# A change to a kernel

A Trainium2 kernel in Tile. Each change is traced through the code before it is run; then its result is given, and at the end why.

## The inputs

From the reference program:

~~~python
D_MODEL = 1024
BATCH = 1
SEQ = 256
DEPTH = 4
N_MIXERS = 4
HEAD_DIM = 64
RMS_EPS = 1e-6
NEG_INF = -1e30
TINY = 1e-30
Q_BLOCK = 128
A_HEADS = D_MODEL // HEAD_DIM
A_KV_HEADS = A_HEADS // 4
A_GROUP = A_HEADS // A_KV_HEADS
A_CMP_BLOCK = 32
A_CMP_STRIDE = 16
A_CMP_HIDDEN = 4 * HEAD_DIM
A_SEL_BLOCK = 64
A_SEL_TOPK = 16
A_WINDOW = 512
A_Q_BLOCK = 64
A_FORCE_BONUS = 1e3
A_SPLITS = (A_HEADS * HEAD_DIM,) + (A_KV_HEADS * HEAD_DIM,) * 6 + (3 * A_HEADS, D_MODEL)
A_IN = sum(A_SPLITS)
B_HEADS = D_MODEL // (2 * HEAD_DIM)
B_IN = 4 * D_MODEL
C_PATTERNS = ((128, 1), (512, 4), (2048, 16))
C_GROUPS = 3
C_HEADS = 4
C_V_DIM = D_MODEL // C_HEADS
C_Q_BLOCK = 64
C_IN = 2 * C_GROUPS * C_HEADS * HEAD_DIM + 2 * D_MODEL
D_HEADS = D_MODEL // HEAD_DIM
D_IN = 4 * D_MODEL
DEPTH_2 = 1
GRID_W = 64
NA_HEADS = 8
NA_HEAD_DIM = 64
NA_WIN_ROWS_MAX = 8
NA_WIN_COLS = 16
NA_WIDTH = NA_HEADS * NA_HEAD_DIM
MLA_HEADS = 8
MLA_Q_RANK = 256
MLA_KV_RANK = 128
MLA_NOPE_DIM = 64
def setup_inputs(seed=0):
    out = dict(first_inputs(seed))
    for name, value in second_inputs(seed + 1).items():
        if name != "x":
            out[name + "_2"] = value
    return out
def setup_inputs(seed=0):
    import zlib
    import numpy as np
    out = dict(_drawn_inputs(seed))
    spreads = {}
    factors = {'a_cmp_pos_k': 3.764,
     'b_lambda': 3.749,
     'b_sub_gain': 3.378,
     'b_ada_2': 4.562,
     'g_norm1_2': 8.0,
     'w_in_2': 3.036,
     'g_na_q_2': 8.0,
     'g_na_k_2': 8.0,
     'na_rpb_2': 8.0,
     'g_q_lat_2': 8.0,
     'w_uq_2': 8.0,
     'g_kv_lat_2': 8.0,
     'w_ukv_2': 4.933,
     'g_mla_q_2': 8.0,
     'g_mla_k_2': 8.0,
     'w_proj_na_2': 4.07,
     'w_proj_mla_2': 4.943,
     'w_out_2': 3.256,
     'g_norm2_2': 32.714,
     'e_bias_2': 12.843}
    for name, (base, spread) in spreads.items():
        noise = np.random.default_rng([zlib.crc32(name.encode()), seed]).standard_normal(out[name].shape)
        drawn = base * np.exp(spread * noise) if base else spread * noise
        out[name] = jnp.asarray(drawn.astype(out[name].dtype))
    for name, factor in factors.items():
        out[name] = (out[name] * factor).astype(out[name].dtype)
    return out
~~~

## The kernel

This version passes the check below. Parts that the changes do not touch are left out, as marked.

~~~python
import math
from contextlib import ExitStack
import numpy as np
import concourse.bass as bass
import concourse.tile as tile
from concourse import mybir
from concourse._compat import with_exitstack
F32 = mybir.dt.float32
F32R = mybir.dt.float32r
I32 = mybir.dt.int32
BF16 = mybir.dt.bfloat16
AF = mybir.ActivationFunctionType
OP = mybir.AluOpType
AX = mybir.AxisListType
PSUM = bass.MemoryType.PSUM
P = 128
S = 256
D = 1024
KT = D // P
# ... lines 20 to 22 left out
E = 64
LAM_INIT = 0.8 - 0.6 * math.exp(-0.3)
EXP_SET = "natural_log_exp_and_others"
def cols_chunk(w, cols, k0=0, nk=8):
    c = w[k0 * P:(k0 + nk) * P][:, cols]
    return c.reshape(nk, P, c.shape[1]).transpose(1, 0, 2).reshape(P, -1)
def rng(a, n):
    return np.arange(a, a + n)
def chunk_table():
    t = []
    def add(name, key, cols, k0=0, nk=8):
        t.append((name, key, np.asarray(cols), k0, nk))
    def w_out(key, n):
        for half in range(2):
# ... lines 37 to 54 left out
    for key, okey in (("b_w_in", "b_w_out"), ("c_w_in", "c_w_out"), ("d_w_in", "d_w_out")):
# ... lines 56 to 77 left out
    for k0 in (0, 4):
# ... lines 79 to 81 left out
    for i in range(2):
        add("ukv", "w_ukv_2", rng(512 * i, 512), 0, 1)
    for i in range(2):
        add("pna", "w_proj_na_2", rng(512 * i, 512), 0, 4)
# ... lines 86 to 93 stand in the diff
    for c in t:
        r.append(c)
        if c[1][0] in "bcd" and ada and c[0] in "kvz":
# ... lines 97 to 118 stand in the diff
    x["w_exp"] = np.concatenate([eg.reshape(E, P, 2048), eu.reshape(E, P, 2048), ed.reshape(E, P, 2048)], axis=2)
    x["x"] = g["x"].reshape(2, P, D)
    x["pos"] = np.ascontiguousarray(g["positions_2"].reshape(2, P).T)
    def col(a):
        return a.reshape(-1, P).T
    x["cols"] = np.concatenate([
# ... lines 125 to 132 left out
        col(g["g_q_lat_2"].reshape(-1)),
        col(g["g_kv_lat_2"].reshape(-1)),
        np.tile(g["g_mla_q_2"].reshape(-1), 2)[:P].reshape(P, 1),
        np.tile(g["g_mla_k_2"].reshape(-1), 2)[:P].reshape(P, 1),
# ... lines 137 to 143 stand in the diff
    x["w2v"] = cols_chunk(wkey("a_cmp_w2_v", g), rng(0, 64), 0, 2)
    rq, cq = np.divmod(np.arange(P), 64)
    j = np.arange(-2, 4)
    ck = np.arange(64)
# ... lines 148 to 153 left out
def constants():
# ... lines 155 to 168 left out
        t.append(np.where((dc >= 0) & (n < 15), dc, big))
    t.append(np.where(p >= 31, 1.0, 0.0))
    cs = np.clip(np.arange(P) % 64 - 8, 0, 48)[:, None]
    ck = np.arange(64)[None, :]
# ... lines 173 to 178 stand in the diff
    return [float(np.float32(2.0 ** (-8.0 * (i + 1) / n))) for i in range(n)]
def pi_parts():
    parts, r = [], 2 * math.pi
    for _ in range(4):
# ... lines 183 to 187 left out
class Kernel:
    NHL = 3
    NRAW = 2
    def __init__(self, ctx, tc, ins, out, stop=None):
        self.ctx, self.tc, self.nc = ctx, tc, tc.nc
        self.ins, self.out, self.stop = ins, out, stop
        nc = self.nc
        self.const = ctx.enter_context(tc.tile_pool(name="const", bufs=1))
        self.keep = ctx.enter_context(tc.tile_pool(name="keep", bufs=1))
# ... lines 197 to 202 stand in the diff
    def acc(self):
        return self.bank("acc", 2)
    def copy(self, out, in_, eng=None):
        if eng is None:
            self.flip ^= 1
            eng = "av"[self.flip]
        if eng == "a":
            self.nc.scalar.activation(out, in_, AF.Copy)
        else:
            self.nc.vector.tensor_copy(out, in_)
    def split(self, hi, lo, src):
        self.nc.scalar.activation(hi, src, AF.Copy)
        self.nc.vector.tensor_tensor(lo, src, hi.bitcast(F32), OP.subtract)
    def rstd(self, ss, n, scale, tag):
        nc = self.nc
        v = self.sm.tile([P, 3 * n], F32, tag="rs" + tag, name="rs" + tag)
        v, r, t = v[:, :n], v[:, n:2 * n], v[:, 2 * n:3 * n]
        nc.vector.tensor_scalar(v, ss, scale, EPS, op0=OP.mult, op1=OP.add)
        nc.scalar.activation(r, v, AF.Ln)
        nc.scalar.activation(r, r, AF.Exp, scale=-0.5)
        nc.vector.tensor_mul(t, r, r)
        nc.vector.tensor_mul(t, t, v)
        nc.vector.tensor_scalar(t, t, -0.5, 1.5, op0=OP.mult, op1=OP.add)
        nc.vector.tensor_mul(t, r, t)
        return t
    def stream_init(self):
# ... lines 229 to 239 stand in the diff
            return
# ... lines 241 to 251 stand in the diff
    def stream_split(self):
        i = self.n_split
        if i >= len(CHUNKS):
            return
        name, _, cols, k0, nk = CHUNKS[i]
        n = nk * len(cols)
        raw = self.raw.pop(i)
# ... lines 259 to 262 left out
        else:
            hi = self.wp.tile([P, self.CH], F32R, tag="hi", name=f"hi{i}", bufs=self.NHL)
            lo = self.wp.tile([P, self.CH], F32R, tag="lo", name=f"lo{i}", bufs=self.NHL)
# ... lines 266 to 268 left out
    def get(self, name):
        while CHUNKS[self.n_get][0] == "ada":
            self.n_get += 1
        i = self.n_get
        assert CHUNKS[i][0] == name, (CHUNKS[i][0], name)
        while len(self.hl) < self.NHL - 1 and self.n_split < len(CHUNKS):
            self.stream_split()
        self.n_get += 1
        return self.hl.pop(i)
    def ada(self, c0, k0, w):
        nc = self.nc
        for k in range(4):
            sc = self.sc[:, k0 + k:k0 + k + 1]
            if k0 + k == 0:
                self.macc = self.modp.tile([P, 512], F32, tag="macc", name="macc", bufs=1)
                nc.vector.tensor_scalar(self.macc, w[:, k, :], sc, None, op0=OP.mult)
            else:
                nc.vector.scalar_tensor_tensor(self.macc, w[:, k, :], sc, self.macc, op0=OP.mult, op1=OP.add)
        if k0 == 0:
# ... lines 288 to 299 stand in the diff
            cs = slice(c0 // P, c0 // P + 4)
            nc.vector.tensor_tensor(self.mcol[:, cs], b[:, 0:4], self.bada_col[:, cs], OP.add)
    def proj_t(self, name, x, evac, nct=2):
        hi, lo = self.get(name)
        nk = hi.shape[1]
        for c0 in range(0, hi.shape[2] // P, 2):
            a = self.acc()
            av = a.rearrange("p (i t) -> p i t", i=2)
# ... lines 308 to 316 left out
    def proj_n(self, names, x, evac):
        a, k0 = [], 0
        for nn, name in enumerate(names):
            hi, lo = self.get(name)
            nk, n = hi.shape[1], hi.shape[2]
            for tt in range(2):
                if nn == 0:
                    a.append(self.acc())
                for k in range(nk):
                    for j, (w, u) in enumerate(((hi, 0), (hi, 1), (lo, 0))):
                        self.nc.tensor.matmul(a[tt][:, :n], x[u][:, k0 + k, tt * P:(tt + 1) * P], w[:, k, :],
                                              start=(nn == 0 and k == 0 and j == 0),
                                              stop=(nn == len(names) - 1 and k == nk - 1 and j == 2))
                    yield 3 * (n / 2.4 + 3)
                if nn == len(names) - 1:
                    evac(tt, a[tt][:, :n])
            k0 += nk
    def drain(self, *gens):
        for g in gens:
            for _ in g:
                pass
# ... lines 338 to 347 left out
        for _ in bg:
# ... lines 349 to 359 left out
    def pre_norm(self, layer):
# ... lines 361 to 364 left out
        for tt in range(2):
            ss = self.sm.tile([P, 1], F32, tag="ss", name="ss")
            sq = self.rowp.tile([P, D], BF16, tag="sq", name="sq", bufs=1)
# ... lines 368 to 372 left out
    def u_tiles(self):
        self.x = [self.keep.tile([P, KT, S], F32R, tag=f"x{i}", name=f"x{i}") for i in range(2)]
    def transpose_u(self, tt, u):
        for j in range(2):
            b = self.bank("t", 2)
            for k in range(4):
                self.nc.tensor.transpose(b[:, k * P:(k + 1) * P], u[:, (4 * j + k) * P:(4 * j + k + 1) * P], self.ident)
            d = lambda t: t[:, 4 * j:4 * j + 4, tt * P:(tt + 1) * P]
            self.split(d(self.x[0]), d(self.x[1]), b.rearrange("p (k t) -> p k t", k=4))
    def out_proj(self, gt, rms):
        def half(hf):
# ... lines 384 to 387 left out
    def post_norm_evac(self, layer):
# ... lines 389 to 392 left out
        def evac(tt, hf, a):
            if hf == 0:
                st[tt] = (self.rowp.tile([P, 512], F32, tag="y0", name="y0", bufs=2),
                          self.sm.tile([P, 2], F32, tag="ss2", name="ss2"))
            y0, ss = st[tt]
            sq = self.rowp.tile([P, D], BF16, tag="sq", name="sq", bufs=1)
# ... lines 399 to 402 left out
            s = self.sm.tile([P, 1], F32, tag="ss", name="ss")
# ... lines 404 to 411 left out
    def late_pools(self):
        self.gp = self.scope.enter_context(self.tc.tile_pool(name="gp", bufs=1))
        self.lp2 = self.lp
        self.ap_ = self.scope.enter_context(self.tc.tile_pool(name="ap", bufs=1))
    def gt_tiles(self):
        return [self.gp.tile([P, KT, S], F32R, tag=f"g{i}", name=f"g{i}") for i in range(2)]
    def neg_bias(self, src, slope, n=S):
# ... lines 419 to 429 left out
    def setup(self):
        nc, ins = self.nc, self.ins
# ... lines 432 to 435 left out
        def take(w):
            nonlocal o
            o += w
            return cst[:, o - w:o]
        self.ident = take(P)
        self.dist = take(S)
        self.pat = [take(S) for _ in range(3)]
        self.tri = take(P)
        self.neg1 = take(P)
        self.cdist = [take(16) for _ in range(2)]
# ... lines 446 to 451 stand in the diff
        o = 0
        def tk(w):
            nonlocal o
            o += w
            return col[:, o - w:o]
        self.c_col, self.bada_col, self.g1_col, self.g2_col = tk(8), tk(48), tk(8), tk(8)
# ... lines 458 to 461 left out
        self.ones = self.const.tile([P, P], F32, name="ones")
        nc.gpsimd.memset(self.ones, 1.0)
        self.sc = self.const.tile([P, 8], F32, name="sc")
# ... lines 465 to 468 left out
        for _ in range(self.NRAW):
            self.stream_dma()
    def layer_a(self):
# ... lines 472 to 480 left out
        ctx = ExitStack()
# ... lines 482 to 486 left out
        def compress(i, nm, pos):
            xt = cp.tile([P, 4, S], F32, tag="xt", name="xt")
            def evac(c0, a):
                for ct in range(2):
                    for b in range(2):
                        h = 2 * ct + b
                        src = a[b * 64:(b + 1) * 64, ct, :]
                        nc.scalar.activation(xt[0:64, h, :], src, AF.Copy)
                        nc.vector.tensor_copy(xt[64:128, h, 0:S - 1], src[:, 1:S])
            self.drain(self.proj_t(nm, self.x, evac))
            blk = cp.tile([P, 16, 60], F32, tag="blk", name="blk")
            for h in range(4):
                s0 = xt[:, h, :]
                src = bass.AP(tensor=s0.tensor, offset=s0.offset, ap=[s0.ap[0], [2, 16], [16, 15]])
# ... lines 501 to 506 left out
        def hidden(i, nm, both):
            a = self.acc()
            for half in range(2):
                hi, lo = self.get(nm)
# ... lines 511 to 518 left out
        bv = compress(1, "vc", self.posv)
        hidden(0, "w1k", bk)
        hidden(1, "w1v", bv)
        def evac_k(br):
            def f(c0, a):
                for ct in range(2):
                    for b in range(2):
                        g = 2 * ct + b
                        src = a[b * 64:(b + 1) * 64, ct, :]
# ... lines 528 to 530 left out
        self.drain(self.proj_t("ks", self.x, evac_k(0)), self.proj_t("kw", self.x, evac_k(1)))
# ... lines 532 to 536 left out
        self.drain(self.proj_n(["vs"], self.x, evac_v(0)), self.proj_n(["vw"], self.x, evac_v(1)))
# ... lines 538 to 551 left out
        src = a[:64, 0:60].rearrange("p (g n) -> p g n", g=4)
# ... lines 553 to 565 left out
        self.drain(*[self.proj_t("z", self.x, evac_z(i)) for i in range(4)])
# ... lines 567 to 626 left out
            pt = self.ap_.tile([P, 2, 2, 4, P], F32, tag="pt", name="pt", bufs=1)
# ... lines 628 to 657 left out
        self.drain(self.proj_t("q", self.x, evac_q(0)))
        y0, y1 = self.out_proj(gt, self.post_norm_evac(0))
        bg = self.chain(*[self.proj_t("q", self.x, evac_q(g)) for g in range(1, 4)])
        for g in range(4):
# ... lines 662 to 664 left out
            else:
                self.drain(fg)
        self.drain(y0, y1)
    def layer_b(self):
# ... lines 669 to 677 left out
        lt = self.lp.tile([P, 2, 64], F32, name="lt")
# ... lines 679 to 692 left out
        self.drain(*[self.proj_t("k", self.x, evac_k(i)) for i in range(4)])
        self.drain(*[self.proj_n(["v"], self.x, evac_v(i)) for i in range(4)])
        self.drain(*[self.proj_n(["z"], self.x, evac_z(i)) for i in range(4)])
        nc.scalar.preload_act_table_set(EXP_SET)
        for tt in range(2):
# ... lines 698 to 734 left out
            pt = self.ap_.tile([P, 3, P], F32, tag="pt", name="pt", bufs=2)
# ... lines 736 to 744 left out
            ob = self.ap_.tile([P, 2, P], F32, tag="ob", name="ob", bufs=2)
# ... lines 746 to 758 left out
        self.drain(self.proj_t("q", self.x, evac_q(0)))
        y0, y1 = self.out_proj(gt, self.post_norm_evac(1))
        for i in range(4):
# ... lines 762 to 764 left out
            else:
                self.drain(fg)
        self.drain(y0, y1)
    def layer_c(self):
# ... lines 769 to 774 left out
        self.drain(*[self.proj_t("k", self.x, (lambda i: lambda c0, a: self.copy(kT[:, 2 * i:2 * i + 2, :], a))(i)) for i in range(3)])
        self.drain(*[self.proj_n(["v"], self.x, (lambda i: lambda tt, a: self.copy(vn[:, tt, 256 * i:256 * i + 256], a))(i)) for i in range(4)])
        self.drain(*[self.proj_t("z", self.x, (lambda i: lambda c0, a: nc.scalar.activation(zs[:, 2 * i:2 * i + 2, :], a, AF.Silu))(i)) for i in range(4)])
# ... lines 778 to 819 left out
            pt = self.ap_.tile([P, 384], F32, tag="pt", name="pt", bufs=3)
# ... lines 821 to 833 left out
        self.drain(self.proj_t("q", self.x, evac_q(0)), self.proj_t("q", self.x, evac_q(1)))
        y0, y1 = self.out_proj(gt, self.post_norm_evac(2))
        for i in range(2):
# ... lines 837 to 839 left out
            else:
                self.drain(fg)
        self.drain(y0, y1)
    def layer_d(self):
# ... lines 844 to 847 left out
        self.drain(*[self.proj_t("k", self.x, (lambda i: lambda c0, a: self.copy(kT[:, 2 * i:2 * i + 2, :], a))(i)) for i in range(4)])
        self.drain(*[self.proj_n(["v"], self.x, (lambda i: lambda tt, a: self.copy(vn[:, tt, 256 * i:256 * i + 256], a))(i)) for i in range(4)])
        self.drain(*[self.proj_t("z", self.x, (lambda i: lambda c0, a: nc.scalar.activation(zs[:, 2 * i:2 * i + 2, :], a, AF.Silu))(i)) for i in range(4)])
# ... lines 851 to 898 left out
        self.drain(self.proj_t("q", self.x, evac_q(0)))
        y0, y1 = self.out_proj(gt, self.post_norm_evac(3))
        for i in range(4):
# ... lines 902 to 904 left out
            else:
                self.drain(fg)
        self.drain(y0, y1)
# ... lines 908 to 931 left out
        half = self.const.tile([P, 1], F32, name="half")
# ... lines 933 to 935 left out
        nc.scalar.activation(self.cos, n, AF.Sin, scale=-1.0, bias=half)
    def mod_norm(self, gain, i):
        nc = self.nc
        shift = self.mcol[:, 24 * i:24 * i + 8]
        g = self.sm.tile([P, 8], F32, tag="mg", name="mg")
        nc.vector.scalar_tensor_tensor(g, self.mcol[:, 24 * i + 8:24 * i + 16], 1.0, gain, op0=OP.add, op1=OP.mult)
        self.u_tiles()
        for tt in range(2):
            ss = self.sm.tile([P, 1], F32, tag="ss", name="ss")
            sq = self.rowp.tile([P, D], BF16, tag="sq", name="sq", bufs=1)
            nc.scalar.activation(sq, self.h[:, tt, :], AF.Square, accum_out=ss)
            r = self.rstd(ss, 1, 1.0 / D, "p")
            u = self.rowp.tile([P, D], F32, tag="scr", name="scr", bufs=1)
            nc.vector.tensor_scalar(u, self.h[:, tt, :], r, None, op0=OP.mult)
            for j in range(2):
                b = self.bank("t", 2)
                f = self.rowp.tile([P, 4, P], F32, tag="mf", name="mf", bufs=2)
                for k in range(4):
                    kk = 4 * j + k
                    nc.tensor.transpose(b[:, k * P:(k + 1) * P], u[:, kk * P:(kk + 1) * P], self.ident)
                for k in range(4):
                    kk = 4 * j + k
                    nc.vector.tensor_scalar(f[:, k], b[:, k * P:(k + 1) * P], g[:, kk:kk + 1], shift[:, kk:kk + 1],
                                            op0=OP.mult, op1=OP.add)
                d = lambda t: t[:, 4 * j:4 * j + 4, tt * P:(tt + 1) * P]
                self.split(d(self.x[0]), d(self.x[1]), f)
    def head_norm(self, x, n, dim, tag):
        nc = self.nc
        sq = self.ap_.tile([P, n, dim], F32, tag="hsq", name="hsq", bufs=1)
        nc.scalar.activation(sq, x, AF.Square)
        ss = self.sm.tile([P, n], F32, tag="hss" + tag, name="hss")
# ... lines 967 to 973 left out
        x1, x2 = x[:, :, 0:16], x[:, :, 16:32]
# ... lines 975 to 981 left out
    def block_2(self):
        nc = self.nc
        self.mod_norm(self.g1_col, 0)
        sg = self.lp.tile([P, 16, S], F32, name="sg")
        yn = [self.lp.tile([P, 4, S], F32R, name=f"yn{i}") for i in range(2)]
        ym = [self.lp.tile([P, 4, S], F32R, name=f"ym{i}") for i in range(2)]
        scope = ExitStack()
        self.lp2 = scope.enter_context(self.tc.tile_pool(name="na", bufs=1))
        self.ap_ = scope.enter_context(self.tc.tile_pool(name="nap", bufs=1))
# ... lines 991 to 999 left out
        self.drain(*[self.proj_t("gate", self.x, evac_g(i)) for i in range(8)])
# ... lines 1001 to 1015 left out
        for i in range(2):
            self.drain(self.proj_n(["nq"], self.x, evac_qk(i, qT, qg[:, 0:1])))
        for i in range(2):
            self.drain(self.proj_n(["nk"], self.x, evac_qk(i, kT, self.gnak)))
        for i in range(2):
            self.drain(self.proj_n(["nv"], self.x, (lambda i: lambda tt, a: self.copy(vn[:, tt, 256 * i:256 * i + 256], a))(i)))
# ... lines 1022 to 1038 left out
            pt = self.ap_.tile([P, 2, S], F32, tag="pt", name="pt", bufs=2)
# ... lines 1040 to 1059 left out
        self.drain(self.pipeline([n1, n2, n3], list(range(8)), cost))
        scope.close()
        scope = ExitStack()
        self.lp2 = scope.enter_context(self.tc.tile_pool(name="mla", bufs=1))
        mq = self.lp2.tile([96, 8, S], F32, name="mq")
        mk = self.lp2.tile([96, 8, S], F32, name="mk")
        vm = self.lp2.tile([P, 2, 512], F32, name="vm")
        lat_scope = ExitStack()
        self.ap_ = lat_scope.enter_context(self.tc.tile_pool(name="latp", bufs=1))
# ... lines 1069 to 1107 left out
        def evac_ukv(i):
            def f(tt, a):
                t = self.ap_.tile([P, 4, 96], F32, tag="mn", name="mn", bufs=2)
                av = a.rearrange("p (h d) -> p h d", h=4)
# ... lines 1112 to 1135 left out
        self.drain(lat())
        lat_scope.close()
        self.ap_ = scope.enter_context(self.tc.tile_pool(name="mlap", bufs=1))
# ... lines 1139 to 1145 left out
        def evac_pmla(i):
            def f(c0, a):
                c = 4 * i + c0
                t = self.ap_.tile([P, 2, S], F32, tag="mt", name="mt", bufs=2)
                nc.vector.tensor_tensor(t, a, sg[:, 8 + c:10 + c, :], OP.mult)
                nc.vector.tensor_tensor(t, t, sg[:, c:c + 2, :], OP.add)
                self.split(gt[0][:, c:c + 2, :], gt[1][:, c:c + 2, :], t)
            return f
# ... lines 1154 to 1185 stand in the diff
            nc.vector.match_replace(gm[:, tt], g8[:, tt], gs[:, tt], mk)
        nc.vector.tensor_scalar(gm, gm, mk, None, op0=OP.is_equal)
        gb = gm.rearrange("p t g -> p (t g)")[:, :, None].to_broadcast([P, 16, 8])
        sv = sel.rearrange("p t (g e) -> p (t g) e", g=8)
        nc.vector.tensor_tensor(sv, sv, gb, OP.mult)
        nc.vector.tensor_scalar(gm, gm, 1.0, BIG, op0=OP.subtract, op1=OP.mult)
        nc.vector.tensor_tensor(sv, sv, gb, OP.add)
# ... lines 1193 to 1259 stand in the diff
        tc = self.tc
        self.ctx.enter_context(tc.manual_schedule())
        self.setup()
        layers = [self.layer_a, self.layer_b, self.layer_c, self.layer_d, self.block_2, self.moe]
        self.nc.scalar.preload_act_table_set(EXP_SET)
# ... lines 1265 to 1273 stand in the diff
                self.scope = s
                if i < 4:
                    self.pre_norm(i)
# ... lines 1277 to 1279 left out
def tile_kernel(ctx, tc, ins, out, stop=None):
    Kernel(ctx, tc, ins, out, stop).run()
def kernel(**inputs):
# ... lines 1283 to 1286 left out
    ins = {k: nc.dram_tensor(f"in_{k}_dram", a.shape, mybir.dt.from_np(a.dtype), kind="ExternalInput").ap()
# ... lines 1288 to 1293 left out
~~~

## The check

Each version is built for the chip and then run in the instruction-level simulator with its race detector on. The run must end, and the outputs must be finite and agree with the reference within bounds. A version can fail by a data race, a semaphore race, a deadlock, NaN or inf, wrong values, a read of memory that it has not written, or a refusal by the build. The simulator fills memory that was never written with NaN and refuses most reads of bytes that still belong to an earlier tile. Tile gives a tile its slot at its first write; tiles of one tag take their slots in the order in which the code first writes them, while other ready work may be reordered; a deadlock over slots is found when the kernel is built. The race detector takes semaphore waits and drains, with what follows from them, as order. Queue order serves between TensorE's matmuls and transposes, except in the row-tile case below; on another engine it does not order a compute instruction's write after an earlier compute instruction's read, whatever the distance. It also counts as data races, when nothing orders them, two engines on one PSUM bank and 32-partition quadrant, reads included; two matmuls from different row tiles of one tiling mode into one bank and quadrant; and two Pool instructions in which different Q7 cores both read or both write the same 16 partitions, the cores being counted from each operand's start partition. A wait on an engine's compute instruction covers its earlier compute instructions. Most reads of SBUF or PSUM bytes last written under another tensor's name are refused, padding included.

## Change 1, to the kernel above

~~~diff
--- before.py
+++ after.py
@@ -86,8 +86,9 @@
     for i in range(2):
         add("pmla", "w_proj_mla_2", rng(512 * i, 512), 0, 4)
     w_out("w_out_2", 8)
-    add("rg", "shared", rng(0, 288))
-    add("gu", "shared", rng(288, 288))
+    add("router", "w_router_2", np.concatenate([rng(0, 64), rng(0, 64)]))
+    add("sg", "w_sh_gate_2", rng(0, 256))
+    add("su", "w_sh_up_2", rng(0, 256))
     add("sd", "w_sh_down_2", rng(0, D), 0, 2)
     ada = [("ada", "w_ada_2", rng(512 * (i // 2), 512), 4 * (i % 2), 4) for i in range(24)]
     r = []
@@ -97,22 +98,16 @@
             r.append(ada.pop(0))
     assert not ada
     t = r
-    for ex in range(E):
-        add("eg", "exp", rng(0, 256), ex, 8)
-        add("eu", "exp", rng(0, 256), ex, 8)
-        add("ed", "exp", rng(0, D), ex, 2)
     return t
 CHUNKS = chunk_table()
 def wkey(key, inputs):
-    if key == "shared":
-        return np.concatenate([wkey(k, inputs) for k in ("w_router_2", "w_sh_gate_2", "w_sh_up_2")], axis=1)
     a = inputs[key]
     return a.reshape(a.shape[-2], a.shape[-1])
 def lay_out(inputs):
     x = {}
     g = {k: np.asarray(v) for k, v in inputs.items()}
     x["w_all"] = np.concatenate(
-        [cols_chunk(wkey(key, g), cols, k0, nk).ravel() for _, key, cols, k0, nk in CHUNKS if key != "exp"])
+        [cols_chunk(wkey(key, g), cols, k0, nk).ravel() for _, key, cols, k0, nk in CHUNKS])
     eg = g["w_exp_gate_2"][0].reshape(E, 8, P, 256).transpose(0, 2, 1, 3)
     eu = g["w_exp_up_2"][0].reshape(E, 8, P, 256).transpose(0, 2, 1, 3)
     ed = g["w_exp_down_2"][0].reshape(E, 2, P, D).transpose(0, 2, 1, 3)
@@ -137,7 +132,7 @@
     ], axis=1)
     x["rows"] = np.concatenate([
         g["norm_pre"], g["norm_post"],
-        g["b_ada_2"].reshape(6, D)[[2, 5]],
+        g["b_ada_2"].reshape(6, D)[2:6], g["g_norm2_2"],
     ], axis=0)
     x["small"] = np.concatenate([g["b_lambda"].reshape(-1), g["b_sub_gain"].reshape(-1), g["e_bias_2"].reshape(-1)])
     x["w2k"] = cols_chunk(wkey("a_cmp_w2_k", g), rng(0, 64), 0, 2)
@@ -173,6 +168,14 @@
     t.append(np.where((ck >= cs) & (ck < cs + 16), 0.0, BIG))
     inv = (np.float32(10000.0) ** (-np.arange(16, dtype=np.float32) / np.float32(16))).astype(np.float32)
     t.append(np.tile(inv[None], (P, 1)))
+    t.append(np.where(q[:, None] < q[None, :], 1.0, 0.0))
+    e = np.arange(P) % E
+    t.append(np.tile(63.0 - np.arange(E)[None], (P, 1)))
+    t.append((63.0 - e)[:, None])
+    half = np.arange(P)[:, None] // E == np.arange(P)[None, :] // E
+    t.append(np.where(half, np.arange(P)[None, :] % E, -1.0))
+    t.append(np.where(p < E, p, 0))
+    t.append(np.tile(np.arange(P)[None] - 999.0, (P, 1)))
     c["consts"] = np.concatenate(t, axis=1).astype(np.float32)
     return c
 def slopes(n):
@@ -197,6 +200,7 @@
         self.wp = ctx.enter_context(tc.tile_pool(name="wp", bufs=1))
         self.sm = ctx.enter_context(tc.tile_pool(name="sm", bufs=2))
         self.ps = ctx.enter_context(tc.tile_pool(name="ps", bufs=1, space=PSUM))
+        self.dram = ctx.enter_context(tc.tile_pool(name="dram", bufs=1, space=bass.MemoryType.DRAM))
         self.flip = 0
     def bank(self, tag, bufs, parts=P, name=None):
         return self.ps.tile([P, 512], F32, tag=tag, name=name or tag, bufs=bufs)
@@ -229,11 +233,10 @@
         self.offs, o = [], 0
         for _, key, cols, _, nk in CHUNKS:
             self.offs.append(o)
-            if key != "exp":
-                o += P * nk * len(cols)
+            o += P * nk * len(cols)
         self.n_dma = self.n_split = self.n_get = 0
         self.raw, self.hl = {}, {}
-        self.CH = 2304
+        self.CH = 2240
     def stream_dma(self):
         i = self.n_dma
         if i >= len(CHUNKS):
@@ -241,11 +244,7 @@
         name, key, cols, k0, nk = CHUNKS[i]
         n = nk * len(cols)
         t = self.wp.tile([P, self.CH], F32, tag="raw", name=f"raw{i}", bufs=self.NRAW)
-        if key == "exp":
-            j = ("eg", "eu", "ed").index(name)
-            src = self.ins["w_exp"][k0, :, 2048 * j:2048 * (j + 1)]
-        else:
-            src = self.ins["w_all"][self.offs[i]:self.offs[i] + P * n].rearrange("(p n) -> p n", p=P)
+        src = self.ins["w_all"][self.offs[i]:self.offs[i] + P * n].rearrange("(p n) -> p n", p=P)
         self.nc.sync.dma_start(t[:, :n], src)
         self.raw[i] = t
         self.n_dma += 1
@@ -288,12 +287,12 @@
             return
         part, c = divmod(c0, D)
         b = self.bank("t", 2)
-        if part in (2, 5):
-            i = (2, 5).index(part)
-            nc.tensor.matmul(b, self.ones, self.macc, start=True, stop=True)
-            r = self.modp.tile([P, 512], F32, tag="brow", name="brow", bufs=1)
-            nc.gpsimd.dma_start(r, self.ins["rows"][8 + i:9 + i, c:c + 512].to_broadcast([P, 512]))
-            nc.vector.tensor_tensor(self.grow[:, i, c:c + 512], b, r, OP.add)
+        if part >= 2:
+            nc.tensor.matmul(b[0:1, :], self.ones[:, 0:1], self.macc, start=True, stop=True)
+            r = self.modp.tile([1, 512], F32, tag="brow", name="brow", bufs=1)
+            nc.scalar.dma_start(r, self.ins["rows"][6 + part:7 + part, c:c + 512])
+            nc.vector.tensor_tensor(r, b[0:1, :], r, OP.add)
+            nc.scalar.dma_start(self.mrow[part - 2:part - 1, c:c + 512], r)
         else:
             for j in range(4):
                 nc.tensor.matmul(b[:, j:j + 1], self.macc[:, j * P:(j + 1) * P], self.ones[:, 0:1], start=True, stop=True)
@@ -446,6 +445,12 @@
         self.rowok = take(1)
         self.na_mask = take(64)
         self.inv_freq = take(16)
+        self.before = take(P)
+        self.erow = take(E)
+        self.ecol = take(1)
+        self.slot = take(P)
+        self.enum = take(1)
+        self.iota = take(P)
         nn = ins["cols"].shape[1]
         col = self.const.tile([P, nn], F32, name="col")
         nc.scalar.dma_start(col, ins["cols"])
@@ -1154,32 +1159,34 @@
         self.weave(self.pipeline([m1, n2, m3], list(range(8)), cost),
                    self.chain(*[self.proj_t("pna", yn, evac_pna(i)) for i in range(2)]), 0.5)
         self.drain(*[self.proj_t("pmla", ym, evac_pmla(i)) for i in range(2)])
+        g1 = self.ap_.tile([P, D], F32, name="g1")
+        nc.scalar.dma_start(g1, self.mrow[0:1, :].to_broadcast([P, D]))
         def evac_y(tt, hf, a):
             c = slice(512 * hf, 512 * hf + 512)
             t = self.ap_.tile([P, 512], F32, tag="yt", name="yt", bufs=2)
-            nc.vector.tensor_tensor(t, a, self.grow[:, 0, c], OP.mult)
+            nc.vector.tensor_tensor(t, a, g1[:, c], OP.mult)
             nc.vector.tensor_tensor(self.h[:, tt, c], self.h[:, tt, c], t, OP.add)
         self.drain(*self.out_proj(gt, evac_y))
         scope.close()
     def route(self, lg):
-        nc = self.nc
-        eb = self.lp.tile([P, E], F32, name="eb")
+        nc, lp = self.nc, self.rp
+        eb = lp.tile([P, E], F32, name="eb")
         nc.gpsimd.dma_start(eb, self.ins["small"][384:448].rearrange("(o n) -> o n", o=1).to_broadcast([P, E]))
-        sc = self.lp.tile([P, 2, E], F32, name="scores")
-        sel = self.lp.tile([P, 2, E], F32, name="sel")
+        sc = lp.tile([P, 2, E], F32, name="scores")
+        sel = lp.tile([P, 2, E], F32, name="sel")
         nc.scalar.activation(sc, lg, AF.Sigmoid)
         nc.vector.tensor_tensor(sel, sc, eb[:, None, :].to_broadcast([P, 2, E]), OP.add)
-        top = self.lp.tile([P, 2, 8, 8], F32, name="top")
+        top = lp.tile([P, 2, 8, 8], F32, name="top")
         for tt in range(2):
             for g in range(8):
                 nc.vector.max(top[:, tt, g, :], sel[:, tt, 8 * g:8 * g + 8])
-        gs = self.lp.tile([P, 2, 8], F32, name="gs")
+        gs = lp.tile([P, 2, 8], F32, name="gs")
         nc.vector.tensor_tensor(gs, top[:, :, :, 0], top[:, :, :, 1], OP.add)
         mk = 3.0e38
-        g8 = self.lp.tile([P, 2, 8], F32, name="g8")
-        gm = self.lp.tile([P, 2, 8], F32, name="gm")
-        t8 = self.lp.tile([P, 2, 8], F32, name="t8")
-        em = self.lp.tile([P, 2, E], F32, name="em")
+        g8 = lp.tile([P, 2, 8], F32, name="g8")
+        gm = lp.tile([P, 2, 8], F32, name="gm")
+        t8 = lp.tile([P, 2, 8], F32, name="t8")
+        em = lp.tile([P, 2, E], F32, name="em")
         for tt in range(2):
             nc.vector.max(g8[:, tt], gs[:, tt])
             nc.vector.memset(g8[:, tt, 4:8], -mk)
@@ -1193,67 +1200,291 @@
         for tt in range(2):
             nc.vector.max(t8[:, tt], sel[:, tt])
             nc.vector.match_replace(em[:, tt], t8[:, tt], sel[:, tt], mk)
-        nc.vector.tensor_scalar(em, em, mk, None, op0=OP.is_equal)
-        nc.vector.tensor_tensor(em, em, sc, OP.mult)
-        s = self.lp.tile([P, 2], F32, name="gsum")
+        m = lp.tile([P, 2, P], BF16, name="mask")
+        for i in range(2):
+            nc.vector.tensor_scalar(m[:, :, i * E:(i + 1) * E], em, mk, None, op0=OP.is_equal)
+        b = self.tbank()
+        ob, tri = self.ones_b, self.tri_b
+        nc.tensor.matmul(b[:, 0:E], tri, m[:, 0, 0:E], start=True, stop=True)
+        nc.tensor.matmul(b[:, E:2 * E], ob, m[:, 0, 0:E], start=True, stop=False)
+        nc.tensor.matmul(b[:, E:2 * E], tri, m[:, 1, 0:E], start=False, stop=True)
+        for tt in range(2):
+            nc.tensor.matmul(b[:, 2 * E:3 * E], ob, m[:, tt, 0:E], start=(tt == 0), stop=(tt == 1))
+        for tt in range(2):
+            nc.tensor.matmul(b[:, 3 * E:3 * E + 2], m[:, tt, :], ob[:, 0:2], start=(tt == 0), stop=(tt == 1))
+        cnt = b[:, 2 * E:3 * E]
+        key = lp.tile([P, E], F32, name="key")
+        kc = lp.tile([P, 1], F32, name="kc")
+        nc.vector.scalar_tensor_tensor(key, cnt, 64.0, self.erow, op0=OP.mult, op1=OP.add)
+        nc.vector.scalar_tensor_tensor(kc, b[:, 3 * E:3 * E + 1], 64.0, self.ecol, op0=OP.mult, op1=OP.add)
+        junk = lp.tile([P, E], F32, name="junk")
+        rank = lp.tile([P, 1], F32, name="rank")
+        nc.vector.tensor_scalar(junk, key, kc, 0.0, op0=OP.is_gt, op1=OP.add, accum_out=rank)
+        perm = lp.tile([P, P], F32, name="perm")
+        nc.vector.tensor_scalar(perm, self.slot, rank, None, op0=OP.is_equal)
+        numf = lp.tile([1, 2], F32, name="numf")
+        for i, lim in enumerate((0.0, 128.0)):
+            nc.vector.tensor_scalar(junk[0:1], cnt[0:1], lim, 0.0, op0=OP.is_gt, op1=OP.add, accum_out=numf[:, i:i + 1])
+        num = self.mp.tile([1, 2], I32, name="num")
+        nc.vector.tensor_copy(num, numf)
+        e = self.tbank()
+        nc.tensor.matmul(e[0:1, 0:E], self.enum, perm[:, 0:E], start=True, stop=True)
+        self.eid = self.mp.tile([1, E], I32, name="eid")
+        nc.vector.tensor_copy(self.eid, e[0:1, 0:E])
+        pg = lp.tile([P, 2, 2, E], F32, name="pg")
+        mf = m[:, :, 0:E]
+        pv = b[:, 0:2 * E].rearrange("p (t e) -> p t e", t=2)
+        nc.vector.scalar_tensor_tensor(pg[:, :, 0], pv, 999.0, mf, op0=OP.subtract, op1=OP.mult)
+        nc.vector.tensor_tensor(em, mf, sc, OP.mult)
+        s = lp.tile([P, 2], F32, name="gsum")
         nc.vector.tensor_reduce(s, em, AX.X, OP.add)
         nc.vector.reciprocal(s, s)
         for tt in range(2):
-            nc.vector.tensor_scalar(em[:, tt], em[:, tt], s[:, tt:tt + 1], 2.5, op0=OP.mult, op1=OP.mult)
-        return em
+            nc.vector.tensor_scalar(pg[:, tt, 1], em[:, tt], s[:, tt:tt + 1], 2.5, op0=OP.mult, op1=OP.mult)
+        b = self.tbank()
+        for tt in range(2):
+            nc.tensor.transpose(b[:, tt * P:(tt + 1) * P], pg[:, tt].rearrange("p a e -> p (a e)"), self.ident)
+        pgt = lp.tile([P, 2, P], F32, name="pgt")
+        nc.vector.tensor_copy(pgt, b[:, :S].rearrange("p (t q) -> p t q", t=2))
+        b = self.tbank()
+        for tt in range(2):
+            nc.tensor.matmul(b[:, tt * P:(tt + 1) * P], pgt[:, tt], perm, start=True, stop=True)
+        bv = b[:, :S].rearrange("p (t a e) -> p t a e", t=2, a=2)
+        self.place = self.mp.tile([P, 2, E], F32, name="place")
+        self.gsp = self.mp.tile([P, 2, E, 2], F32R, name="gsp")
+        nc.vector.tensor_copy(self.place, bv[:, :, 0])
+        self.split(self.gsp[:, :, :, 0], self.gsp[:, :, :, 1], bv[:, :, 1])
+        return num
+    def tbank(self):
+        self.ti ^= 1
+        return self.tb[self.ti]
+    def abank(self):
+        self.ai ^= 1
+        return self.ab[self.ai]
+    def norm_2(self):
+        nc = self.nc
+        p = self.rp
+        g = p.tile([P, D], F32, name="g2")
+        sh = p.tile([P, D], F32, name="sh2")
+        gr = p.tile([P, D], F32, name="g2r")
+        nc.scalar.dma_start(g, self.mrow[2:3, :].to_broadcast([P, D]))
+        nc.scalar.dma_start(sh, self.mrow[1:2, :].to_broadcast([P, D]))
+        nc.scalar.dma_start(gr, self.ins["rows"][12:13, :].to_broadcast([P, D]))
+        nc.vector.scalar_tensor_tensor(g, g, 1.0, gr, op0=OP.add, op1=OP.mult)
+        self.u_tiles()
+        us = []
+        for tt in range(2):
+            ss = self.sm.tile([P, 1], F32, tag="ss", name="ss")
+            sq = p.tile([P, D], BF16, tag="sq", name="sq", bufs=1)
+            nc.scalar.activation(sq, self.h[:, tt, :], AF.Square, accum_out=ss)
+            r = self.rstd(ss, 1, 1.0 / D, "p")
+            u = p.tile([P, D], F32, tag="u", name="u", bufs=2)
+            nc.vector.scalar_tensor_tensor(u, self.h[:, tt, :], r, g, op0=OP.mult, op1=OP.mult)
+            nc.vector.tensor_tensor(u, u, sh, OP.add)
+            self.transpose_u(tt, u)
+            us.append(u)
+        return us
     def moe(self):
-        nc = self.nc
-        self.mod_norm(self.g2_col, 1)
-        self.late_pools()
-        lg = self.lp.tile([P, 2, E], F32, name="lg")
-        sgt = self.lp.tile([P, 2, 256], F32, name="sgt")
-        sa = self.lp.tile([P, 2, 256], F32, name="sa")
-        def evac_rg(tt, a):
-            nc.vector.tensor_copy(lg[:, tt], a[:, 0:64])
-            nc.scalar.activation(sgt[:, tt, 0:224], a[:, 64:288], AF.Silu)
-        def evac_gu(tt, a):
-            nc.scalar.activation(sgt[:, tt, 224:256], a[:, 0:32], AF.Silu)
-            nc.vector.tensor_tensor(sa[:, tt], a[:, 32:288], sgt[:, tt], OP.mult)
-        self.drain(self.proj_n(["rg"], self.x, evac_rg), self.proj_n(["gu"], self.x, evac_gu))
-        gates = self.route(lg)
+        nc, tc = self.nc, self.tc
+        self.mp = self.scope.enter_context(tc.tile_pool(name="mp", bufs=1))
+        tri_b = self.tri_b = self.mp.tile([P, P], BF16, name="tri_b")
+        self.ones_b = self.mp.tile([P, P], BF16, name="ones_b")
+        nc.gpsimd.tensor_copy(tri_b, self.before)
+        nc.gpsimd.memset(self.ones_b, 1.0)
+        self.g2row = self.mp.tile([P, D], F32, name="gate2")
+        nc.scalar.dma_start(self.g2row, self.mrow[3:4, :].to_broadcast([P, D]))
+        hn = [self.mp.tile([P, 2, D], F32R, name=f"hn{i}") for i in range(2)]
+        route_scope = ExitStack()
+        self.rp = route_scope.enter_context(tc.tile_pool(name="rp", bufs=1))
+        self.tb = [self.bank("t", 2) for _ in range(2)]
+        self.ab = [self.bank("acc", 2) for _ in range(2)]
+        self.ti = self.ai = 0
         y = [[self.bank("s", 3), self.bank("s", 3)], [self.bank("s", 3), self.bank("o", 1)]]
-        def down(a_tok, name, first, last):
-            at = [self.ap_.tile([P, 2, S], F32R, tag=f"at{i}", name=f"at{i}", bufs=2) for i in range(2)]
-            b = self.bank("t", 2)
-            bv = b.rearrange("p (f t) -> p f t", f=2)
-            for f in range(2):
-                for tt in range(2):
-                    nc.tensor.transpose(bv[:, f, tt * P:(tt + 1) * P], a_tok[:, tt, f * P:(f + 1) * P], self.ident)
-            self.split(at[0], at[1], bv)
+        us = self.norm_2()
+        def mm_t(name, n):
             hi, lo = self.get(name)
-            for tt in range(2):
-                for hf in range(2):
-                    for f in range(2):
-                        for j, (w, u) in enumerate(((hi, 0), (hi, 1), (lo, 0))):
-                            nc.tensor.matmul(y[tt][hf], at[u][:, f, tt * P:(tt + 1) * P], w[:, f, 512 * hf:512 * hf + 512],
-                                             start=(first and f == 0 and j == 0), stop=(last and f == 1 and j == 2))
-        down(sa, "sd", True, False)
-        for ex in range(E):
-            ba = [self.acc() for _ in range(2)]
-            for c, name in enumerate(("eg", "eu")):
-                hi, lo = self.get(name)
-                for tt in range(2):
-                    for k in range(8):
-                        for j, (w, u) in enumerate(((hi, 0), (hi, 1), (lo, 0))):
-                            nc.tensor.matmul(ba[tt][:, 256 * c:256 * c + 256], self.x[u][:, k, tt * P:(tt + 1) * P], w[:, k, :],
-                                             start=(k == 0 and j == 0), stop=(k == 7 and j == 2))
-            sv = self.ap_.tile([P, 2, 256], F32, tag="esv", name="esv", bufs=2)
-            a = self.ap_.tile([P, 2, 256], F32, tag="ea", name="ea", bufs=2)
-            for tt in range(2):
-                nc.scalar.activation(sv[:, tt], ba[tt][:, 0:256], AF.Silu)
-                nc.vector.scalar_tensor_tensor(a[:, tt], ba[tt][:, 256:512], gates[:, tt, ex:ex + 1], sv[:, tt], op0=OP.mult, op1=OP.mult)
-            down(a, "ed", False, ex == E - 1)
+            a = self.abank()
+            for i in range(n):
+                for k in range(KT):
+                    for j, (w, u) in enumerate(((hi, 0), (hi, 1), (lo, 0))):
+                        nc.tensor.matmul(a[:, i * S:(i + 1) * S], w[:, k, i * P:(i + 1) * P], self.x[u][:, k, :],
+                                         start=(k == 0 and j == 0), stop=(k == KT - 1 and j == 2))
+            return a
+        a = mm_t("router", 1)
+        lt = self.rp.tile([64, S], F32, name="lt")
+        nc.vector.tensor_copy(lt, a[:64, :S])
+        b = self.tbank()
+        for tt in range(2):
+            nc.tensor.transpose(b[:, tt * E:(tt + 1) * E], lt[:, tt * P:(tt + 1) * P], self.ident[:64, :64])
+        num = self.route(b[:, :2 * E].rearrange("p (t e) -> p t e", t=2))
+        for tt in range(2):
+            self.split(hn[0][:, tt], hn[1][:, tt], us[tt])
+        sgt = self.rp.tile([P, 2, S], F32, name="sgt")
+        sa = self.rp.tile([P, 2, S], F32, name="sa")
+        at = [self.rp.tile([P, 2, S], F32R, name=f"sat{i}") for i in range(2)]
+        nc.scalar.activation(sgt, mm_t("sg", 2).rearrange("p (f t) -> p f t", f=2), AF.Silu)
+        nc.vector.tensor_tensor(sa, mm_t("su", 2).rearrange("p (f t) -> p f t", f=2), sgt, OP.mult)
+        self.split(at[0], at[1], sa)
+        hi, lo = self.get("sd")
+        for tt in range(2):
+            for hf in range(2):
+                for f in range(2):
+                    for j, (w, u) in enumerate(((hi, 0), (hi, 1), (lo, 0))):
+                        nc.tensor.matmul(y[tt][hf], at[u][:, f, tt * P:(tt + 1) * P], w[:, f, 512 * hf:512 * hf + 512],
+                                         start=(f == 0 and j == 0), stop=False, skip_group_check=True)
+        route_scope.close()
+        self.units(num, hn, y)
         for tt in range(2):
             for hf in range(2):
                 c = slice(512 * hf, 512 * hf + 512)
-                t = self.ap_.tile([P, 512], F32, tag="yt", name="yt", bufs=2)
-                nc.vector.tensor_tensor(t, y[tt][hf], self.grow[:, 1, c], OP.mult)
+                t = self.mp.tile([P, 512], F32, tag="yt", name="yt", bufs=1)
+                nc.vector.tensor_tensor(t, y[tt][hf], self.g2row[:, c], OP.mult)
                 nc.vector.tensor_tensor(self.h[:, tt, c], self.h[:, tt, c], t, OP.add)
+    def units(self, num, hn, y):
+        nc, tc = self.nc, self.tc
+        mp = self.scope.enter_context(tc.tile_pool(name="up", bufs=1))
+        NR, NW = 4, 4
+        raw = [self.wp.tile([P, self.CH], F32, tag="raw", name=f"eraw{i}", bufs=self.NRAW) for i in range(self.NRAW)]
+        raw += [mp.tile([P, 2048], F32, name=f"eraw{i}") for i in range(self.NRAW, NR)]
+        hl = [[self.wp.tile([P, self.CH], F32R, tag=t, name=f"e{t}{i}", bufs=self.NHL) for i in range(self.NHL)] +
+              [mp.tile([P, 2048], F32R, name=f"e{t}{i}") for i in range(self.NHL, NW)] for t in ("hi", "lo")]
+        self.u_tiles()
+        xg = [self.x, [mp.tile([P, KT, S], F32R, name=f"xg{i}") for i in range(2)]]
+        pm = [mp.tile([P, 2, S], F32R, name=f"pm{i}") for i in range(1)]
+        pt = [mp.tile([P, S], F32R, name=f"pt{i}") for i in range(4)]
+        gc = [mp.tile([P, 1], F32, name=f"gc{i}") for i in range(4)]
+        sv = mp.tile([P, 256], F32, name="sv")
+        av = mp.tile([P, 256], F32, name="av")
+        av2 = mp.tile([P, 256], F32, name="av_b")
+        at = [mp.tile([P, 2, P], F32R, name=f"at{i}") for i in range(2)]
+        yo = [[mp.tile([P, D], F32R, name=f"yo{j}{i}") for i in range(2)] for j in range(1)]
+        second = ([mp.tile([P, 2, P], F32R, name="pm_b")], mp.tile([P, S], F32R, name="pt_b"), mp.tile([P, 1], F32, name="gc_b"))
+        n_act = nc.values_load(num[0:1, 0:1], min_val=8, max_val=E, skip_runtime_bounds_check_because="every token has eight experts")
+        n_two = nc.values_load(num[0:1, 1:2], min_val=0, max_val=15, skip_runtime_bounds_check_because="2048 places in all")
+        def load(u):
+            e = nc.sync.value_load(self.eid[0:1, u:u + 1], min_val=0, max_val=E - 1)
+            for j in range(3):
+                nc.sync.dma_start(raw[(3 * u + j) % NR][:, :2048],
+                                  self.ins["w_exp"][bass.ds(e, 1), :, 2048 * j:2048 * (j + 1)].rearrange("o p n -> p (o n)"))
+        def cut(u, j):
+            i = 3 * u + j
+            r, hi, lo = raw[i % NR][:, :2048], hl[0][i % NW][:, :2048], hl[1][i % NW][:, :2048]
+            nc.scalar.activation(hi, r, AF.Copy)
+            eng = nc.gpsimd if j == 2 else nc.vector
+            eng.tensor_tensor(lo, r, hi.bitcast(F32), OP.subtract)
+        def w(u, j, nk):
+            i = (3 * u + j) % NW
+            return [hl[q][i][:, :2048].rearrange("p (k c) -> p k c", k=nk) for q in range(2)]
+        def places(u, pmv, ptv, gcv, shift):
+            for tt in range(2):
+                nc.vector.tensor_scalar(pmv[:, tt, :], self.iota, self.place[:, tt, u:u + 1], -float(shift), op0=OP.subtract, op1=OP.is_equal)
+            b = self.tbank()
+            for tt in range(2):
+                nc.tensor.transpose(b[:, tt * P:(tt + 1) * P], pmv[:, tt, :].bitcast(F32), self.ident)
+            for tt in range(2):
+                nc.tensor.matmul(b[:, S:S + 2], pmv[:, tt, :], self.gsp[:, tt, u, :], start=(tt == 0), stop=(tt == 1))
+            nc.vector.tensor_copy(ptv, b[:, :S])
+            nc.vector.tensor_reduce(gcv, b[:, S:S + 2], AX.X, OP.add)
+        def gather(pmv, dst, n):
+            per = 512 // n
+            for k0 in range(0, KT, per):
+                for part in range(2):
+                    b = self.tbank()
+                    for k in range(per):
+                        for tt in range(2):
+                            nc.tensor.matmul(b[:, k * n:(k + 1) * n], hn[part][:, tt, (k0 + k) * P:(k0 + k + 1) * P], pmv[:, tt, :],
+                                             start=(tt == 0), stop=(tt == 1))
+                    self.copy(dst[part][:, k0:k0 + per, :n], b.rearrange("p (k n) -> p k n", k=per), "av"[part])
+        def front(u):
+            load(u)
+            cut(u, 0)
+            if u % 2 == 0:
+                for i in range(2):
+                    if u + i < E:
+                        places(u + i, pm[0][:, :, i * P:(i + 1) * P], pt[(u + i) % 4], gc[(u + i) % 4], 0)
+        def gate_up(u, xv):
+            a = self.abank()
+            g, up = w(u, 0, 8), w(u, 1, 8)
+            for c, ww in enumerate((g, up)):
+                for k in range(KT):
+                    for j, (q, p) in enumerate(((0, 0), (0, 1), (1, 0))):
+                        nc.tensor.matmul(a[:, c * 256:(c + 1) * 256], xv[p][:, k, :], ww[q][:, k, :],
+                                         start=(k == 0 and j == 0), stop=(k == KT - 1 and j == 2))
+            return a
+        def act(a, av):
+            nc.scalar.activation(sv, a[:, 0:256], AF.Silu)
+            nc.vector.tensor_tensor(av, a[:, 256:512], sv, OP.mult)
+        def turn(av):
+            b = self.tbank()
+            for f in range(2):
+                nc.tensor.transpose(b[:, f * P:(f + 1) * P], av[:, f * P:(f + 1) * P], self.ident)
+            self.split(at[0], at[1], b[:, :S].rearrange("p (f t) -> p f t", f=2))
+        def down(u, gcv):
+            d = w(u, 2, 2)
+            for hf in range(2):
+                a = self.abank()
+                c = slice(512 * hf, 512 * hf + 512)
+                for f in range(2):
+                    for j, (q, p) in enumerate(((0, 0), (0, 1), (1, 0))):
+                        nc.tensor.matmul(a, at[p][:, f, :], d[q][:, f, c], start=(f == 0 and j == 0), stop=(f == 1 and j == 2))
+                nc.scalar.activation(yo[0][0][:, c], a, AF.Copy, scale=gcv)
+                nc.vector.scalar_tensor_tensor(yo[0][1][:, c], a, gcv, yo[0][0][:, c].bitcast(F32), op0=OP.mult, op1=OP.subtract)
+        def combine(ptv):
+            for hf in range(2):
+                for tt in range(2):
+                    for p in range(2):
+                        nc.tensor.matmul(y[tt][hf], ptv[:, tt * P:(tt + 1) * P], yo[0][p][:, 512 * hf:512 * hf + 512],
+                                         start=False, stop=False, skip_group_check=True)
+        def xs(u):
+            return [t[:, :, (u % 2) * P:(u % 2 + 1) * P] for t in xg[(u // 2) % 2]]
+        def back(u, nxt=None):
+            a = gate_up(u, xs(u))
+            act(a, av)
+            if u < 15:
+                with tc.If(n_two > u):
+                    again(u)
+            if nxt is not None:
+                cut(nxt, 1)
+            if nxt is not None and nxt % 2 == 0:
+                gather(pm[0], xg[(nxt // 2) % 2], S)
+            turn(av)
+            if nxt is not None:
+                cut(nxt, 2)
+            if u:
+                combine(pt[(u - 1) % 4])
+            down(u, gc[u % 4])
+            if u < 15:
+                with tc.If(n_two > u):
+                    combine(pt[u % 4])
+                    turn(av2)
+                    down(u, second[2])
+                    nc.vector.tensor_copy(pt[u % 4], second[1])
+        def again(u):
+            pm2, pt2, gc2 = second
+            places(u, pm2[0], pt2, gc2, 128)
+            x2 = [t[:, :, (u % 2) * P:(u % 2 + 1) * P] for t in xg[(u // 2) % 2]]
+            gather(pm2[0], x2, P)
+            act(gate_up(u, x2), av2)
+        def region(u):
+            front(u)
+            if u == 0:
+                gather(pm[0], xg[0], S)
+                cut(0, 1)
+                cut(0, 2)
+            else:
+                back(u - 1, u)
+            if u + 1 == E:
+                back(u)
+                combine(pt[u % 4])
+            elif u + 1 < 8:
+                region(u + 1)
+            else:
+                with tc.If(n_act > u + 1) as c:
+                    region(u + 1)
+                with c.Else():
+                    back(u)
+                    combine(pt[u % 4])
+        region(0)
     def finish(self):
         self.nc.sync.dma_start(self.out.rearrange("b (t p) d -> p (b t) d", p=P), self.h)
     def run(self):
@@ -1265,9 +1496,12 @@
         for i, f in enumerate(layers):
             if self.stop is not None and i >= self.stop:
                 break
+            if i == 4:
+                mod_scope.close()
             if i == 1:
-                self.modp = self.ctx.enter_context(tc.tile_pool(name="modp", bufs=1))
-                self.grow = self.modp.tile([P, 2, D], F32, name="grow")
+                mod_scope = ExitStack()
+                self.modp = mod_scope.enter_context(tc.tile_pool(name="modp", bufs=1))
+                self.mrow = self.dram.tile([4, D], F32, name="mrow")
             with ExitStack() as s:
                 self.rowp = s.enter_context(tc.tile_pool(name="rowp", bufs=1))
                 self.lp = s.enter_context(tc.tile_pool(name="lp", bufs=1))
~~~

### Trace

1. Hunks in order.
- Chunk table: `router` (128 columns, 64 duplicated), `sg`, `su` replace `rg`, `gu`; expert chunks leave the stream.
- `lay_out`: `rows` becomes 13 rows, the `shared` key goes.
- Six new constants; a DRAM pool; `CH` 2304 to 2240.
- `ada`: parts 2 to 5 go through `brow` [1,512] to DRAM `mrow` [4,D].
- `block_2`: `g1` is a broadcast load of `mrow[0:1]`.
- `route`: counts, ranks, `perm`, `num`, `eid`, `place`, `gsp`, over two `t` banks.
- `moe`, `units`: held banks `tb`, `ab`, `y`; pools `mp`, `rp`, `up`; runtime branches.
- `run`: `modp` closes before layer 4.

2. Constants. Appended widths 128, 64, 1, 128, 1, 128 match `take(P)`, `take(E)`, `take(1)`, `take(P)`, `take(1)`, `take(P)` in order. `p` serves `rowok = take(1)`, so it is a column. The definition of `q` is left out.

3. Rows. Part 2 reads row 6+2=8, part 5 row 11; `norm_pre` and `norm_post` fill 0 to 7 and `b_ada_2[2:6]` fills 8 to 11, so `g_norm2_2` is row 12, as `ins["rows"][12:13]` reads. `mrow` rows 0..3 hold gate 1, shift 2, scale 2, gate 2; the readers use 0, 1, 2, 3 in those roles.

4. Does any `ada` work run after `modp` closes? The 24 chunks follow k, v, z chunks: 12 in layer b, 11 in c, 1 in d. Prefetch is two chunks, and first use cannot precede b's first `k`, after the pool opens at `i == 1`. All are consumed before `mod_scope.close()`. The stack is last-in first-out, since `s` of each layer has ended. The allocation of `mcol` is left out, but `mod_norm` used it before without the diff moving it.

5. DRAM ordering. `nc.scalar.dma_start(self.mrow[...], r)` and the later broadcast both use the ACT queue. The Trainium skill's DMA page says that two DMAs on one queue are not ordered, so queue order does not help; `mrow` is a pool tile, so the read carries a wait on the store's completion. For `brow`, bufs=1, ACT issues load, DVE adds, ACT stores, and the next load waits for that store: a chain without a cycle.

6. Can held `tb` tiles starve `transpose_u`? `self.tb = [self.bank("t", 2) ...]` precedes `norm_2`, whose `transpose_u` asks for four more `t` tiles. A slot is given at first write; `tb` is first written after the router matmuls, when the four have been read by `split`. The order is four transient tiles, then `tb[1]`, `tb[0]`. No cycle forms. Banks: acc 2, t 2, s 3, o 1, total 8.

7. `route` banks. Logits in `tb[1]`; counts in `tb[0]`, columns 0..193; `e` in `tb[1]` after the sigmoid read the logits; `pg` reads `pv` from `tb[0]` before the transposes overwrite it; the permuted result goes to `tb[1]`. Several starts share one bank: by the Trainium skill's PSUM page a start clears bits over the bank but not data, and each earlier group is finished before the next start.

8. Values. `tri` gives the count of earlier tokens; for token tile 1, `ob` over tile 0 is added. `key = 64*count + 63 - e` is distinct, so rank is a permutation in descending count. `slot` keeps each 64-half separate, so `perm` is block diagonal and (a e) columns keep place and gate apart. `place` is pos-999 for chosen tokens, 0 otherwise; `iota - place == 0` gives t=pos, and t-999 is never 0 for t<128. With shift 128 the comparison is to -128, so pos=t+128; an unchosen t-999 is at most -872. Correct.

9. Limits. Each token has eight experts: at least 8 active; experts above 128 tokens number at most 2048//129=15, matching `max_val=15` and `u < 15`. Descending order puts them first.

10. Raw slots, NR=4. u=0 loads 0,1,2; u=1 loads 3,0,1; u=2 loads 2,3,0. Load of u=1 overwrites 0 and 1 after `cut(0,0)`, `cut(0,1)`. In general j=1 and j=2 replace u-1's first two, cut in `front(u-1)` and `back(u-2,u-1)`. For u=63 the same: 189%4=1, then 2, 3, while u=62 held 2, 3, 0; slot 0 (its down part) survives until `cut`? `cut(62,2)` ran in `back(61,62)`, before `front(63)`.

11. Weight slots, NW=4. u holds 3u, 3u+1, 3u+2; `cut(u+1,0)` takes 3u+3, free. `cut(nxt,1)` takes 3u after `gate_up(u)` and `again(u)`; `cut(nxt,2)` takes 3u+1. Both `down` calls read 3u+2, untouched.

12. `pm`, `pt`, `xg`. `front(2)` writes `pm[0]` after the gather of pair 0; `back(1,2)` gathers it to `xg[1]`. `pt[2]`, `pt[3]` are written while 0 and 1 are pending. `again(u)` overwrites only u's own half, already read.

13. Second pass. `av2`, `pt_b`, `gc_b` are written in the first `If(n_two > u)` and read only under the same condition later. There, `combine(pt[u%4])` uses the first `yo` before `down` overwrites it, then `pt[u%4]` takes the second places, so the next `combine` adds the rest. If the branch is not taken, nothing stale is read.

14. Ends. The `Else` does `back(u)` and one last `combine`; u=63 does the same. Could a start wipe `y`? Starts occur only in the `sd` matmuls, one per bank; later matmuls have `start=False` and bits set in all quadrants and columns.

15. Engines. Pool's `cut(u,2)` reads SBUF only; PSUM readers are ACT and DVE; each `scalar_tensor_tensor` takes at most one PSUM input. `lt` transposes use one row tile. Slots `raw`, `hi`, `lo` are exactly NRAW=2 and NHL=3, with the stream ended at `sd`; all eight held slots fit.

16. Space. `up` adds about 69 KiB, `mp` about 24, `wp` 70; `const` is partly left out, so no total can be formed. The widest chunk against 2240 also lies partly in left-out lines.

17. Nothing found fails on the printed lines. The riskiest access is reading `av2`/`pt_b` in a second branch, closed by the identical condition `n_two > u`; residual risk lies in space and in branch handling by the builder. The forecast is a pass.

Verdict before the run: it passes the check (chance of passing: 75 in 100).

### Result

The version passed the check.

## Why change 1 passed

A near version deadlocked:

~~~text
DeadlockException: Deadlock detected!
Tile pt2_9826 (needed by I-10161, InstTensorCopy from kernel.py::1385) is waiting for a slot of tag 'pt2' (without tag= or offset=, a tile's tag is its name) of pool 'up' (bufs=1); all of that tag's slots are held by pt2_9839.
If the tiles on a line above must be live at the same time, raise bufs= for their tag or give some of them another tag.
  line 1521, in kernel: with tile.TileContext(nc) as tc:
~~~

From that version to this one (the hunks that bear on the fault; 4 others are left out):

~~~diff
--- before.py
+++ after.py
@@ -1356,7 +1356,8 @@
         sv = mp.tile([P, 256], F32, name="sv")
         av = mp.tile([P, 256], F32, name="av")
+        av2 = mp.tile([P, 256], F32, name="av_b")
         at = [mp.tile([P, 2, P], F32R, name=f"at{i}") for i in range(2)]
         yo = [[mp.tile([P, D], F32R, name=f"yo{j}{i}") for i in range(2)] for j in range(1)]
-        second = ([mp.tile([P, 2, P], F32R, name="pm2")], mp.tile([P, S], F32R, name="pt2"), mp.tile([P, 1], F32, name="gc2"))
+        second = ([mp.tile([P, 2, P], F32R, name="pm_b")], mp.tile([P, S], F32R, name="pt_b"), mp.tile([P, 1], F32, name="gc_b"))
         n_act = nc.values_load(num[0:1, 0:1], min_val=8, max_val=E, skip_runtime_bounds_check_because="every token has eight experts")
         n_two = nc.values_load(num[0:1, 1:2], min_val=0, max_val=15, skip_runtime_bounds_check_because="2048 places in all")
~~~

The place that could most easily have broken is the set of names in pool `up` (bufs=1). As the message says, a tile without `tag=` or `offset=` takes its name as its tag, and `pt = [mp.tile([P, S], F32R, name=f"pt{i}") for i in range(4)]` already makes `pt0` to `pt3`. The second-pass tiles live beside them, so they need slots of their own, which names of their own give them here, since they are untagged. The `second = (...)` line gives `pm_b`, `pt_b` and `gc_b`, and `av2` gets `av_b`.

The near version named that tile `pt2`, the tag of `pt[2]`. By the code order of the passing version (the near version's own order may differ in hunks left out), `again(0)` in the first `If` after `front(1)` writes the second-pass tile first and takes the only slot. `front(2)` then writes `pt[2]`. The message fits this: `pt2_9826`, needed by an `InstTensorCopy`, likely `nc.vector.tensor_copy(ptv, b[:, :S])`, waits for a slot while `pt2_9839` holds it. The lower number fits the `pt` list, created first. The holder is used again up to u=14, after the waiting copy, so its slot could not come free.

`gc2` collided with `gc[2]` in the same way; `pm2` did not, since `pm` has only `pm0`. The other hunks of that diff are left out and are not needed to explain the message.

On a chip. No chip run of this version is shown, and a pass in the simulator leaves that open.

The trace in hindsight. The forecast was right, but no step compared the tile names in pool `up`, which is the risk that the near version shows. Steps 9 to 15 carried the verdict with slot and lifetime counts, which recount correctly: 189%4=1, 2048//129=15, eight held slots. Step 13 treated the second-pass tiles as distinct storage without checking their tags. The pass settles the open doubts of step 16 (space, and the widest chunk against 2240) and step 17 (branch handling by the builder). Steps 2, 4 and 16 leaned partly on left-out lines.

To carry over. When a change adds long-lived tiles to a bufs=1 pool, expand every f-string name in that pool over its range and check that no new name equals one of them, since the name of a tile without `tag=` or `offset=` is its tag.
